# A change to a kernel

A Trainium2 kernel in raw Bass. Each change is traced through the code before it is run; then its result is given, and at the end why.

## The inputs

From the reference program:

~~~python
D_MODEL = 1024
BATCH = 1
SEQ = 1024
DEPTH = 1
HEAD_DIM = 64
ATTN_GROUPS = ((128, 1), (512, 4), (2048, 16))
HEADS_PER_GROUP = 4
N_ATTN_HEADS = HEADS_PER_GROUP * len(ATTN_GROUPS)
ATTN_WIDTH = N_ATTN_HEADS * HEAD_DIM
ATTN_OUT_WIDTH = HEADS_PER_GROUP * HEAD_DIM
LRU_WIDTH = D_MODEL
LRU_BLOCKS = 16
LRU_BLOCK_WIDTH = LRU_WIDTH // LRU_BLOCKS
LRU_C = 8.0
CONV_WIDTH = 4
N_EXPERTS = 16
CAPACITY_FACTOR = 2
EXPERT_FF = 2 * D_MODEL
ROPE_THETA = 10000.0
NORM_EPS = 1e-6
NEG_INF = -1e30
IN_WIDTH = 3 * ATTN_WIDTH + 2 * LRU_WIDTH + 2 * D_MODEL
IN_SPLITS = (ATTN_WIDTH, 2 * ATTN_WIDTH, 3 * ATTN_WIDTH, 3 * ATTN_WIDTH + LRU_WIDTH,
             3 * ATTN_WIDTH + 2 * LRU_WIDTH, 3 * ATTN_WIDTH + 2 * LRU_WIDTH + D_MODEL)
kernel_name = 'hybrid_dilated_attn_rglru_ec_moe_block'
~~~

The reference program's inputs, by name, type and shape:

~~~text
x: float32 [1, 1024, 1024]
c: float32 [1, 1024]
positions: int32 [1, 1024]
w_ada: float32 [1, 1024, 6144]
b_ada: float32 [1, 6144]
norm1_w: float32 [1, 1024]
w_in: float32 [1, 1024, 6400]
q_norm_w: float32 [1, 12, 64]
k_norm_w: float32 [1, 12, 64]
conv_w: float32 [1, 4, 1, 1024]
conv_b: float32 [1, 1024]
lru_w_a: float32 [1, 2, 16, 64, 64]
lru_b_a: float32 [1, 2, 1024]
lru_w_x: float32 [1, 2, 16, 64, 64]
lru_b_x: float32 [1, 2, 1024]
lru_lambda: float32 [1, 2, 1024]
w_attn_branch: float32 [1, 256, 1024]
w_lru_branch: float32 [1, 1024, 1024]
w_out: float32 [1, 1024, 1024]
norm2_w: float32 [1, 1024]
w_router: float32 [1, 1024, 16]
w_gate: float32 [1, 16, 1024, 2048]
w_up: float32 [1, 16, 1024, 2048]
w_down: float32 [1, 16, 2048, 1024]
~~~

## The kernel

This version passes the check below. Parts that the changes do not touch are left out, as marked.

~~~python
from contextlib import ExitStack
import numpy as np
import concourse.bass as bass
from concourse import mybir
P = 128
F32 = mybir.dt.float32
F32R = mybir.dt.float32r
I32 = mybir.dt.int32
U32 = mybir.dt.uint32
ALU = mybir.AluOpType
ACT = mybir.ActivationFunctionType
AX = mybir.AxisListType
D = 1024
T = 1024
KC = D // P
TT = T // P
HALF = 512
HD = 64
GROUPS = 3
ROWS = 32
# ... lines 21 to 29 left out
RAW = 3
# ... lines 31 to 40 left out
C_ONE = C_ID + P
C_EPS = C_ONE + 1
# ... lines 43 to 54 left out
C_GROUP = C_ROW0 + TT
C_SLOT = C_GROUP + E
# ... lines 57 to 108 left out
class Build:
# ... lines 110 to 114 left out
        self.items = {}
        counts = {"ada": 0, "split": 0, "pe": 0}
        self.freed_by = []
        for kind, n, reader in self.plan:
# ... lines 119 to 134 left out
        self.split_ready = self.sem("split_ready")
        self.pair_done = self.sem("pair_done")
# ... lines 137 to 141 left out
        self.hi = self.sb("hi_ring", [P, 2, D], F32R, ctx)
        self.lo = self.sb("lo_ring", [P, 2, D], F32R, ctx)
# ... lines 144 to 147 left out
    def sem(self, name):
        return self.ctx.enter_context(self.nc.semaphore(name))
# ... lines 150 to 162 left out
        if kind in ("v", "ga", "gl"):
# ... lines 164 to 172 left out
        if kind in ("lru", "vv"):
# ... lines 174 to 177 left out
    def fetch_count(self, sp, total):
        while self.issued < total:
            u = self.issued
            k, m, _ = self.plan[u]
            if u >= RAW:
                group, count = self.freed_by[u - RAW]
# ... lines 184 to 208 left out
        if kind in ("lru", "vv"):
# ... lines 210 to 213 left out
    def shaped(self, ring, kind, slot):
        if kind == "v":
            return ring[:, slot, :].rearrange("p (c n) -> p c n", c=4)
        if kind in ("lru", "vv"):
            return ring[:, slot, :].rearrange("p (c n) -> p c n", c=2)
        if kind == "out":
            return ring[:, slot, :]
        return ring[:, slot, :].rearrange("p (c n) -> p c n", c=KC)
    def split_high(self, act, kind, n, i):
        k = self.items[(kind, n)] + i
        if (kind, n) == ("vv", 2):
            n = 0
        self.arrived(act, kind, n)
        if k >= 2:
            act.wait_ge(self.pair_done, k - 1)
        self.nc.scalar.activation(self.shaped(self.hi, kind, k % 2), self.item(kind, n, i),
                                  ACT.Copy).then_inc(self.hi_ready, 1)
    def split_low(self, dve, kind, n, i):
        k = self.items[(kind, n)] + i
        if (kind, n) == ("vv", 2):
            n = 0
        dve.wait_ge(self.hi_ready, k + 1)
        self.nc.vector.tensor_tensor(self.shaped(self.lo, kind, k % 2), self.item(kind, n, i),
                                     self.shaped(self.hi, kind, k % 2).bitcast(F32),
                                     ALU.subtract).then_inc(self.split_ready, 1)
    def project(self, out2, kind, n, i, moving_hi, moving_lo, halves=(0, 1)):
        k = self.items[(kind, n)] + i
        self.nc.tensor.wait_ge(self.split_ready, k + 1)
        whi, wlo = (self.shaped(r, kind, k % 2) for r in (self.hi, self.lo))
        for half in halves:
            cols = slice(half * HALF, (half + 1) * HALF)
            for c in range(KC):
                for w, a in ((whi, moving_hi), (whi, moving_lo), (wlo, moving_hi)):
                    last = self.nc.tensor.matmul(out2[:, cols], w[:, c, :], a[:, c, cols],
                                                 start=(c == 0 and w is whi and a is moving_hi),
                                                 stop=(c == KC - 1 and w is wlo))
        if 1 in halves:
            last.then_inc(self.pair_done, 1)
        return last
FIRST_COLS, LATER_COLS = slice(0, P), slice(P, T)
class Chain:
    def __init__(self, eng, sem, n=0):
        self.eng, self.sem, self.n = eng, sem, n
# ... lines 257 to 263 left out
def out_low(b, dve, g, n, parts=(0, 1)):
    dve.wait_ge(b.out_hi, n + 1)
    if len(parts) == 2:
        b.nc.vector.tensor_tensor(g.h_lo[:, 2 * n:2 * n + 2, :], b.unit("out", n),
                                  g.h_hi[:, 2 * n:2 * n + 2, :].bitcast(F32), ALU.subtract).then_inc(b.out_read, 1)
# ... lines 269 to 292 left out
        at = 2 * ada_columns(u) + i
        last = b.nc.tensor.matmul(ps_mod[:, at:at + 1], acc[:, u % 2, i * P:(i + 1) * P],
                                  ones_col, start=True, stop=True)
    last.then_inc(acc_free, 1)
def stage_front(b, g):
# ... lines 298 to 303 left out
    with ExitStack() as ctx:
# ... lines 305 to 307 left out
        std_ready, inverted, rstd_hi, rstd_lo = b.sem("qk_std"), b.sem("qk_rstd"), b.sem("rstd_hi"), b.sem("rstd_lo")
        spread_ps, normalised = b.sem("spread_ps"), b.sem("qk_normalised")
        v_ps, v_read, link, mod_ready = b.sem("v_ps"), b.sem("v_read"), b.sem("dve_link"), b.sem("mod_ready")
# ... lines 311 to 317 left out
        h_hi, h_lo, pool_link = b.sem("h_hi"), b.sem("h_lo"), b.sem("pool_link")
# ... lines 319 to 324 left out
        rstd = rot[0:ROWS, :]
        r_split = b.sb("rstd_split", [P, T], F32R, ctx)
        head_rows = b.sb("head_rows", [P, n_heads, HD], F32R, ctx)
        spare = g.v[:, 0:6 * T].rearrange("p (s n) -> p s n", n=T)
        sin, cos, square, turns, raw_qk = (spare[:, 0, :], spare[:, 1, :], spare[:, 2, :], spare[:, 3, :],
                                           spare[:, 4:6, :])
        angle, swapped = rot, turns
# ... lines 332 to 337 stand in the diff
        ps_s = b.ps("ps_headsums", [P, 2, HALF], ctx)
        ps_r = b.ps("ps_spread", [P, HALF], ctx)
        ps_mod = b.ps("ps_mod1", [P, HALF], ctx)
        const, par_a, par_b, mod, cact, acc = g.const, g.par_a, g.par_b, g.mod, g.cact, g.acc
        ps_ada, ps_par = ps_s, ps_r
# ... lines 343 to 353 left out
        halves = [slice(0, HALF), slice(HALF, T)]
# ... lines 355 to 372 left out
        def _(act):
# ... lines 374 to 388 left out
            for t in range(TT):
# ... lines 390 to 394 left out
                nc.scalar.activation(std[:, t:t + 1], ss[:, t:t + 1], ACT.Sqrt, scale=1.0 / D,
                                     bias=const[:, C_EPS:C_EPS + 1]).then_inc(x_std, 1)
            for i in range(2):
                b.split_high(act, "qk", 0, i)
            for t in range(TT // 2, TT):
# ... lines 400 to 402 left out
                for dst, c in ((xt_six[:, 4:6, tile], 0), (xt_two[:, :, tile], 2)):
                    nc.scalar.activation(dst, bank[:, c:c + 2, :], ACT.Copy).then_inc(xt_read_act, 1)
            act.wait_ge(xt_read, dve_reads(TT - 1))
            act.wait_ge(xt_read_act, act_reads(TT - 1))
            for c in range(KC):
                if c == KC - 2:
                    act.wait_ge(folded, 256)
                    act.wait_ge(h_lo, 2)
                    nc.scalar.activation(sin[:, :], angle[:, :], ACT.Sin, scale=const[:, C_SIGN:C_SIGN + 1]).then_inc(trig, 1)
                    nc.scalar.activation(cos[:, :], angle[:, :], ACT.Abs).then_inc(trig, 1)
                    act.wait_ge(trig, 2)
                    nc.scalar.activation(cos[:, :], cos[:, :], ACT.Sin, scale=-1.0,
                                         bias=const[:, C_PI2:C_PI2 + 1]).then_inc(trig, 1)
                act.wait_ge(mod1_ready, c // 2 + 1)
                nc.scalar.activation(g.h_hi[:, c, :], x_t(c), ACT.Identity, scale=mod[:, 8 + c:9 + c],
                                     bias=mod[:, c:c + 1]).then_inc(h_hi, 1)
            b.split_high(act, "qk", 1, 0)
            for j in range(n_qk):
                act.wait_ge(b.pair_done, item(j) + 1)
# ... lines 422 to 426 left out
                nc.scalar.activation(square[:, :], proj_out(j), ACT.Square).then_inc(sq_ready, 1)
                nc.scalar.activation(raw_qk[:, j % 2, :], proj_out(j), ACT.Identity,
                                     scale=par_a[:, w:w + 1]).then_inc(sq_ready, 1)
                if j == 0:
                    for at in (0, ROWS):
                        nc.scalar.activation(head_rows[at:at + ROWS, :, :],
                                             const[at:at + ROWS, C_ID + at:C_ID + at + n_heads].unsqueeze(2).to_broadcast(
                                                 [ROWS, n_heads, HD]), ACT.Copy).then_inc(rstd_hi, 1)
                    nc.scalar.activation(head_rows[2 * ROWS:P, :, :],
                                         const[2 * ROWS:P, C_ID:C_ID + n_heads].unsqueeze(2).to_broadcast(
                                             [P - 2 * ROWS, n_heads, HD]), ACT.Copy).then_inc(rstd_hi, 1)
                    nc.scalar.activation(r_split[2 * ROWS:P, :],
                                         const[2 * ROWS:P, C_ID:C_ID + 1].to_broadcast([P - 2 * ROWS, T]),
                                         ACT.Copy).then_inc(rstd_hi, 1)
# ... lines 441 to 450 left out
            def v0_out(t):
                act.wait_ge(v_ps, t + 1)
                nc.scalar.activation(g.v0[:, t, :], ps_a[:, t % 4, 0:UNIT], ACT.Copy).then_inc(v_read, 1)
            act.wait_ge(rot_read, n_qk)
            for t in range(3):
# ... lines 456 to 470 stand in the diff
                b.split_high(act, "vv", 1, i)
            for t in range(4):
                act.wait_ge(v_ps, V0_TILES + t + 1)
# ... lines 474 to 479 stand in the diff
        @block.gpsimd
        def _(pool):
# ... lines 482 to 498 left out
            for n in range(4):
                for r in range(4):
                    pool.dma_start(angle[ROWS * r:ROWS * (r + 1), n * quarter:(n + 1) * quarter],
                                   compact[ROWS * n:ROWS * (n + 1), :]).then_inc(folded, 16)
        @block.vector
        def _(dve):
# ... lines 505 to 538 left out
            def modulate(c):
                dve.wait_ge(h_hi, c + 1)
                chain(nc.vector.tensor_scalar(x_t(c), x_t(c), mod[:, 8 + c:9 + c], mod[:, c:c + 1], ALU.mult, ALU.add))
                nc.vector.tensor_tensor(g.h_lo[:, c, :], x_t(c), g.h_hi[:, c, :].bitcast(F32), ALU.subtract).then_inc(h_lo, 1)
# ... lines 543 to 562 left out
            for j in range(n_qk):
# ... lines 564 to 569 left out
                if 0 < j < n_qk - 2:
                    b.split_low(dve, "qk", (j + 2) // 2, j % 2)
                elif j:
# ... lines 573 to 580 stand in the diff
            ada_unit(b, dve, chain, 20, acc, g.acc_free, cact)
            def normalise(m):
                j, h = divmod(m, 2)
                dve.wait_ge(spread_ps, m + 1)
                qk, by = place(j)[:, halves[h]], spread[m % 3]
# ... lines 586 to 592 left out
            for k, (r, m, t) in enumerate(vv_steps):
                if V0_TILES - lag + k < n_spread:
                    normalise(V0_TILES - lag + k)
                if (r, m, t) in ((0, 0, 3), (0, 1, 3)):
                    b.split_low(dve, "vv", 1, m)
                if (r, m, t) in ((1, 2, 3), (1, 3, 3)):
# ... lines 599 to 604 stand in the diff
            nc.vector.scalar_tensor_tensor(out=mod[:, 32:40], in0=mod[:, 32:40], scalar=1.0,
                                           in1=par_a[:, A_N2:A_N2 + 8], op0=ALU.add,
                                           op1=ALU.mult).then_inc(mod_ready, 1)
        @block.tensor
        def _(pe):
# ... lines 610 to 617 stand in the diff
                b.arrived(pe, "ada", u)
                if u >= 2:
# ... lines 620 to 656 left out
            def first_two(c):
                pe.wait_ge(h_lo, c + 1)
                for i in range(2):
                    k = item(i)
                    pe.wait_ge(b.split_ready, k + 1)
                    whi, wlo = (b.shaped(r, "qk", k % 2) for r in (b.hi, b.lo))
# ... lines 663 to 666 left out
                    if c == KC - 1:
                        last.then_inc(b.pair_done, 1)
# ... lines 669 to 707 left out
            for part in range(2):
                pe.wait_ge(b.split_ready, k + part + 1)
# ... lines 710 to 713 left out
            for t in range(V0_TILES):
# ... lines 715 to 718 left out
                if t == V0_TILES - 2:
# ... lines 720 to 722 left out
                    first_part.then_inc(b.pair_done, 1)
# ... lines 724 to 726 left out
                if t == V0_TILES - 1:
                    v0_part(t, 1)
                    pe.wait_ge(v_ps, V0_TILES)
                    pe.sem_inc(b.pair_done, 1)
# ... lines 731 to 735 left out
            for k, (r, m, t) in enumerate(vv_steps):
                if t == 0:
                    pe.wait_ge(b.split_ready, vv_item(m) + 1)
                first, final = m == (0, 2)[r], m == vv_last[r]
# ... lines 740 to 751 left out
                if final:
                    last.then_inc(v_ps, 1)
                    if t == 3 and r == 1:
                        pe.wait_ge(v_ps, V0_TILES + 4 * r + 4)
                        pe.sem_inc(b.pair_done, 1)
                elif t == 3 and (r, m) not in ((0, 2), (0, 3)):
                    last.then_inc(b.pair_done, 1)
# ... lines 759 to 761 left out
                    ada_sum(b, pe, {1: 21, 3: 22, 5: 23}[m], acc, g.acc_free, ps_mod, const[:, C_ONE:C_ONE + 1])
def stage_attention(b, g):
# ... lines 764 to 770 stand in the diff
        t_ps, t_read_act, t_read_dve = b.sem("t_ps"), b.sem("t_read_act"), b.sem("t_read_dve")
# ... lines 772 to 777 stand in the diff
        prob_t = [own_t[:, 0, :], own_t[:, 1, :], spare_t[:, 0, :], spare_t[:, 1, :]]
        own0 = b.sb("own0", [P, 2, 2, 2, TT], ctx=ctx)
# ... lines 780 to 783 left out
        ps_s, ps_e = g.ps_proj[:, 0:3, :], g.ps_proj[:, 3, :]
        ps_x, ps_y = (g.ps_proj[:, n:n + 2, :].rearrange("p a n -> p (a n)") for n in (0, 2))
# ... lines 786 to 791 stand in the diff
        row12, row0 = const[:, C_ROW12:C_ROW0], const[:, C_ROW0:C_GROUP]
        spread_bank = lambda h, n: (ps_t, ps_o)[n // 2][:, n % 2, :] if h else ps_e
        block = ctx.enter_context(nc.Block())
        def window(m):
            first, end = max(0, P * m - HD), min(T, P * m + P + HD)
# ... lines 797 to 802 left out
        def _(pe):
            def scores(k):
                h, m = steps[k]
                tile, keys1 = slice(m * P, (m + 1) * P), slice(m // 2 * WINDOW, (m // 2 + 1) * WINDOW)
                at, end, first, last_key = window(m)
# ... lines 808 to 813 left out
                score(0, 2, ps_s[:, 2, 0:P], tile).then_inc(s_ps, 1)
# ... lines 815 to 817 left out
                score(0, 1, ps_s[:, 0, WINDOW:HALF], keys1).then_inc(s_ps, 1)
                pe.wait_ge(s_ps, 3 * k + 1)
                score(1, 2, ps_s[:, 2, P:2 * P], tile).then_inc(s_ps, 1)
            def transpose(u):
# ... lines 822 to 828 left out
                for n in range(2, 5):
                    last = nc.tensor.transpose(flat_t[:, n * P:(n + 1) * P], prob[:, u % SCORED, n * P:(n + 1) * P], ident)
                last.then_inc(t_ps, 1)
            def values(k):
                h, m = steps[k]
                heads = [slice((2 * h + s) * HD, (2 * h + s + 1) * HD) for s in range(2)]
                pe.wait_ge(t_read_act, 2 * k + 2)
                pe.wait_ge(t_read_dve, 2 * k + 2)
                if k >= 2:
                    pe.wait_ge(o_read, k - 1)
                tiles = [(g.v0[:, m + n, :], rows) for n, (_, *rows) in enumerate(blocks0(m))]
                tiles += [(v, (0, P)) for v in (g.v12[:, 2 * (m // 2), :], g.v12[:, 2 * (m // 2) + 1, :], g.v12[:, m, UNIT:])]
# ... lines 841 to 854 stand in the diff
                nc.tensor.matmul(ps_e[:, WINDOW:WINDOW + P], to12, wide[:, 0, 0:P], start=True, stop=True).then_inc(made, 1)
            def join_spread(h, n):
                pe.wait_ge(fed, 3 * h + 3)
                if h:
# ... lines 859 to 864 stand in the diff
                for i in range(4):
                    for s in range(2):
                        at = s * TT + 4 * (n % 2) + i
                        last = nc.tensor.matmul(spread_bank(h, n)[HD * s:HD * (s + 1), i * P:(i + 1) * P],
                                                by[:, at:at + 1].to_broadcast([P, HD]), ident, start=True, stop=True)
                last.then_inc(made, 1)
            parts = [lambda: join_out(0), lambda: None, lambda: join_back(0)] + [lambda n=n: join_spread(0, n) for n in range(4)]
# ... lines 872 to 877 stand in the diff
                        values(k - 2)
                    transpose(2 * k - 1)
                if 0 <= k - JOIN_AT - 1 < len(parts):
# ... lines 881 to 894 stand in the diff
                h, m = steps[u // 2]
                at, end, _, _ = window(m)
                p = prob[:, u % SCORED, :]
                act.wait_ge(max0, u + 1)
                nc.scalar.activation(p[:, at:end], p[:, at:end], ACT.Exp, scale=-1.0, bias=own0[:, h, 0, u % 2, m:m + 1],
                                     accum_out=own0[:, h, 1, u % 2, m:m + 1])
                act.wait_ge(max12, u + 1)
                nc.scalar.activation(p[:, WINDOW:KEYS], p[:, WINDOW:KEYS], ACT.Exp, scale=-1.0,
                                     bias=own12[:, h, 0, u % 2, m:m + 1],
                                     accum_out=own12[:, h, 1, u % 2, m:m + 1]).then_inc(p_ready, 1)
            def evacuate(u):
                act.wait_ge(t_ps, u + 1)
# ... lines 907 to 912 stand in the diff
            for u in range(n_units):
                softmax(u)
# ... lines 915 to 926 stand in the diff
            def maximum(u):
                h, m = steps[u // 2]
                at, end, _, _ = window(m)
                p, s = prob[:, u % SCORED, :], u % 2
                dve.wait_ge(s_ps, 3 * (u // 2) + 3)
                if u >= SCORED:
                    dve.wait_ge(t_ps, u - SCORED + 1)
# ... lines 934 to 944 left out
                dve.sem_inc(s_read, 1)
# ... lines 946 to 949 left out
                nc.vector.tensor_copy(prob_t[u % 4][:, HALF:KEYS], flat_t[:, HALF:KEYS]).then_inc(t_read_dve, 1)
            def keep(k):
# ... lines 952 to 958 stand in the diff
            two = lambda ap: ap.rearrange("p (q r) -> p q r", q=2)
            def join_out(h):
# ... lines 961 to 964 left out
                dve.sem_inc(fed, 1)
            def join_gap(h):
# ... lines 967 to 977 left out
                dve.sem_inc(gap_ready, 1)
            def join_back(h):
# ... lines 980 to 992 left out
                dve.sem_inc(fed, 1)
            def join_scale(h):
# ... lines 995 to 1002 left out
                dve.sem_inc(fed, 1)
            def join_mix(h, n):
                dve.wait_ge(made, 6 * h + 3 + n)
                dve.wait_ge(o_read, TT * (h + 1))
                cols = slice(n % 2 * HALF, (n % 2 + 1) * HALF)
                if n < 2:
                    nc.vector.tensor_tensor(g.attn_t[:, h, cols], out0(h)[:, cols], spread_bank(h, n), ALU.mult).then_inc(mixed, 1)
                    return
                part = out12(h)[:, cols]
                nc.vector.tensor_tensor(part, part, spread_bank(h, n), ALU.mult).then_inc(mixed, 1)
# ... lines 1013 to 1016 left out
            for k in range(len(steps) + 1):
# ... lines 1018 to 1023 left out
                if k:
                    evacuate(2 * k - 1)
# ... lines 1026 to 1032 stand in the diff
                    parts[k - JOIN_AT - 1]()
            keep(len(steps) - 1)
            join_out(1)
# ... lines 1036 to 1043 stand in the diff
    dve.wait_ge(b.pair_done, b.items[("xy", j)] + 1)
    y = g.area[:, (8 + j % 2) * T:(9 + j % 2) * T]
    w = lambda tap: g.par_b[:, B_CW + KC * tap + j:B_CW + KC * tap + j + 1]
    link(b.nc.vector.tensor_scalar(y, x, w(2), g.par_b[:, B_CB + j:B_CB + j + 1], ALU.mult, ALU.add))
    for tap, dst, src in ((0, y[:, 2:T], x[:, 0:T - 2]), (1, y[:, 1:T], x[:, 0:T - 1]), (3, y[:, 0:T - 1], x[:, 1:T])):
        ins = b.nc.vector.scalar_tensor_tensor(out=dst, in0=src, scalar=w(tap), in1=dst, op0=ALU.mult, op1=ALU.add)
        if tap < 3:
            link(ins)
    ins.then_inc(g.conv_done, 1)
def stage_lru(b, g):
# ... lines 1054 to 1060 stand in the diff
        link_act = b.sem("lru_link_act")
        wg = lambda j: g.acc[:, j % 2, :].rearrange("p (w n) -> p w n", n=P)
        recur, inp, decay, root, xc = (g.area[:, 2 * n * T:2 * (n + 1) * T].rearrange("p (a n) -> p a n", a=2)
# ... lines 1064 to 1068 left out
        c4, c2n, half_bias = b.sb("c4", [P, 16], ctx=ctx), b.sb("c2n", [P, 16], ctx=ctx), b.sb("hb", [P, 32], ctx=ctx)
        ps_x, ps_y = g.ps_proj[:, 0:2, :], g.ps_proj[:, 2:4, :]
        ps_ga, ps_gx = b.ps("ps_gate_a", [P, 2, HALF], ctx), b.ps("ps_gate_x", [P, 2, HALF], ctx)
        flat = lambda t: t[:, :, :].rearrange("p a n -> p (a n)")
# ... lines 1073 to 1075 left out
        F, B = 0, 1
# ... lines 1077 to 1099 left out
        @block.scalar
        def _(act):
# ... lines 1102 to 1108 stand in the diff
                nc.scalar.activation(recur[:, way, :], flat(ps_ga), ACT.Tanh, scale=0.5,
                                     bias=half_bias[:, k:k + 1]).then_inc(sem[tanh], 1)
                if j:
                    act.wait_ge(sem[last_read], j)
                nc.scalar.activation(inp[:, way, :], flat(ps_gx), ACT.Tanh, scale=0.5,
                                     bias=half_bias[:, 16 + k:17 + k]).then_inc(sem[tanh], 1)
# ... lines 1115 to 1127 stand in the diff
                    b.split_high(act, "xy", j + 2, i)
                elif j + 2 == KC:
                    b.split_high(act, "ga", 0, i)
                elif i == 0:
                    b.split_high(act, "gl", 0, 0)
            for j in range(KC):
# ... lines 1134 to 1137 left out
                if j + 1 == KC:
                    act.wait_ge(sem["lru_done"], KC - 1)
                    act.wait_ge(b.pair_done, b.items[("ga", 0)] + 1)
                    nc.scalar.activation(g.gate(0), flat(ps_x), ACT.Tanh, scale=0.5).then_inc(g.gate_tanh, 1)
                for way in (F, B):
                    nc.scalar.activation(root[:, way, :], root[:, way, :], ACT.Sqrt).then_inc(sem["sqrt"], 1)
# ... lines 1144 to 1146 left out
            act.wait_ge(b.pair_done, b.items[("ga", 0)] + 2)
            nc.scalar.activation(g.third_gate, flat(ps_y), ACT.Tanh, scale=0.5).then_inc(g.gate_tanh, 1)
        @block.vector
        def _(dve):
            link = g.dve_chain = Chain(dve, g.dve_chain.sem, g.dve_chain.n)
            def conv_of(j):
                if j >= 2:
                    dve.wait_ge(sem["lru_done"], j - 1)
                conv(b, g, dve, link, j, flat(ps_x))
            def before_root(j, way, tanh):
# ... lines 1157 to 1171 stand in the diff
            link(nc.vector.reciprocal(s, s))
            link(nc.vector.tensor_tensor(s, e, s, ALU.mult))
            link(nc.vector.tensor_tensor(s2, s, s, ALU.mult))
            link(nc.vector.tensor_scalar(q, s2, 1.0 / 17, None, ALU.mult))
            for n in (15, 13, 11, 9, 7, 5, 3):
                link(nc.vector.scalar_tensor_tensor(out=q, in0=q, scalar=1.0 / n, in1=s2, op0=ALU.add, op1=ALU.mult))
            link(nc.vector.scalar_tensor_tensor(out=q, in0=q, scalar=1.0, in1=s, op0=ALU.add, op1=ALU.mult))
            link(nc.vector.tensor_scalar(q, q, 2.0, None, ALU.mult))
            link(nc.vector.tensor_scalar(s, par[:, B_LAM:B_LAM + 16], -1.0, 0.0, ALU.mult, ALU.max))
            link(nc.vector.tensor_tensor(q, q, s, ALU.add))
            link(nc.vector.tensor_scalar(c4[:, :], q, -4.0, None, ALU.mult))
# ... lines 1183 to 1189 stand in the diff
                elif j + 2 == KC:
                    b.split_low(dve, "ga", 0, i)
                elif i == 0:
                    b.split_low(dve, "gl", 0, 0)
            for j in range(KC):
                if j + 1 < KC:
                    conv_of(j + 1)
                next_item(j, 0)
# ... lines 1198 to 1209 stand in the diff
                    b.split_low(dve, "gl", 0, 1)
                dve.wait_ge(sem["scan_f"], j + 1)
                link(nc.vector.tensor_tensor(h, h, inp[:, B, :], ALU.add))
                dve.wait_ge(sem["gelu_done"], j + 1)
                nc.vector.tensor_tensor(g.lru_t[:, j, :], g.lru_t[:, j, :], h, ALU.mult).then_inc(sem["lru_done"], 1)
        @block.tensor
        def _(pe):
# ... lines 1217 to 1225 left out
            def second_gate(chunks):
                k = b.items[("ga", 0)] + 1
                pe.wait_ge(b.split_ready, k + 1)
                whi, wlo = (b.shaped(ring, "ga", k % 2) for ring in (b.hi, b.lo))
                for c in chunks:
                    for h in range(2):
                        cols = slice(h * HALF, (h + 1) * HALF)
                        for m, (w, a) in enumerate(((whi, g.h_hi), (whi, g.h_lo), (wlo, g.h_hi))):
                            last = nc.tensor.matmul(ps_y[:, h, :], w[:, c, :], a[:, c, cols],
                                                    start=(c == 0 and m == 0), stop=(c == KC - 1 and m == 2))
                    if c == KC - 1:
                        last.then_inc(b.pair_done, 1)
# ... lines 1238 to 1251 stand in the diff
                pe.wait_ge(sem["tanh_f"], 2 * j + 2)
                gates(j, B, "gates_b")
# ... lines 1254 to 1258 left out
def merge_parts(b, g, ctx):
# ... lines 1260 to 1275 left out
    flat = lambda t: t[:, :, :].rearrange("p a n -> p (a n)")
# ... lines 1277 to 1286 left out
    def piece_free(eng, k):
        if k >= 2 and k % 2 == 0:
            eng.wait_ge(piece_done, k // 2)
        elif k >= 2:
            eng.wait_ge(b.pair_done, lru_item(k - 2) + 1)
    def leave(eng, step, banks, copy):
        o, h = steps[step]
        for n in banks:
            if n < 3:
                eng.wait_ge(step_ps, 3 * step + n + 1)
            else:
                eng.wait_ge(b.pair_done, lru_item(KC * step + KC - 1) + 1)
            copy(g.merged[:, 4 * o + n, h * HALF:(h + 1) * HALF], ps_b[:, n, :])
    def merge_sync(sp):
        b.fetch_count(sp, len(b.plan))
    def merge_scalar(act):
        copy = lambda dst, src: nc.scalar.activation(dst, src, ACT.Copy).then_inc(left_act, 1)
        def tanh(p):
            act.wait_ge(b.pair_done, item(p) + 1)
            if p >= 4:
                act.wait_ge(merged_done, 2 * (p // 4) - 1 + p % 2)
            for cols in (FIRST_COLS, LATER_COLS) if p == n_gates - 1 else (slice(0, T),):
                nc.scalar.activation(gate(p)[:, cols], gate_out(p)[:, cols], ACT.Tanh, scale=0.5).then_inc(gate_tanh, 1)
        for k in range(n_pieces):
# ... lines 1311 to 1315 left out
            nc.scalar.activation(piece_hi[:, k % 2, :], piece(k), ACT.Copy).then_inc(piece_hi_ready, 1)
# ... lines 1317 to 1379 left out
        def add(c, cols=slice(0, T), part=0):
# ... lines 1381 to 1434 left out
    def merge_tensor(pe):
        b.project(gate_out(3), *gate_of(3), g.h_hi, g.h_lo, halves=(1,))
        for k in range(n_pieces):
# ... lines 1438 to 1441 left out
            whi, wlo = (b.shaped(r, "lru", lru_item(k) % 2)[:, c % 2, :] for r in (b.hi, b.lo))
# ... lines 1443 to 1481 left out
        whi, wlo = (b.shaped(r, "gl", k % 2) for r in (b.hi, b.lo))
# ... lines 1483 to 1497 left out
def out_parts(b, g, ctx, out, h2_dram):
# ... lines 1499 to 1504 left out
    sem = {n: b.sem("out_" + n) for n in names}
# ... lines 1506 to 1513 left out
    part, group_sum = b.sb("router_part", [P, P], ctx=ctx), g.const[:, C_GROUP:C_SLOT]
# ... lines 1515 to 1521 left out
    const, mod = g.const, g.mod
# ... lines 1523 to 1569 left out
    def out_scalar(act):
        def row(r):
            act.wait_ge(sem["rows_ps"], ROW_ORDER.index(r) + 1)
            for h, bank in enumerate(row_banks(r)):
                nc.scalar.activation(rows(r)[:, h * HALF:(h + 1) * HALF], bank, ACT.Copy,
                                     scale=0.5 if r == 0 else 1.0).then_inc(sem["rows_ready"], 1)
# ... lines 1576 to 1602 left out
        def square(t, h):
            act.wait_ge(sem["x1_ready"], 2 * t + h + 1)
            nc.scalar.activation(squares[:, col_half(h)], x1[:, t % 2, col_half(h)], ACT.Square,
                                 accum_out=stat[:, t % 2, 3 * h:3 * h + 1]).then_inc(sem["square"], 1)
        for t in range(TT):
# ... lines 1608 to 1612 left out
            act.wait_ge(sem["square"], 2 * t + 2)
            act.wait_ge(sem["mean_of"], t + 1)
            nc.scalar.activation(stat[:, t % 2, 1:2], stat[:, t % 2, 3:4], ACT.Sqrt, scale=1.0 / D,
                                 bias=stat[:, t % 2, 4:5]).then_inc(sem["std"], 1)
# ... lines 1617 to 1641 left out
        pool.dma_start(token, d["const"][:, C_TOKEN:C_ALL]).then_inc(sem["token_in"], 16)
# ... lines 1643 to 1655 left out
        chain = g.dve_chain = Chain(dve, g.dve_chain.sem, g.dve_chain.n)
# ... lines 1657 to 1689 left out
                    dve.wait_ge(sem["square"], 2 * t + 1)
# ... lines 1691 to 1725 left out
        chain(nc.vector.scalar_tensor_tensor(out=picked_out, in0=ranks, scalar=slot, in1=token, op0=ALU.is_equal,
                                             op1=ALU.mult, accum_out=token_f[:, :]))
# ... lines 1728 to 1843 left out
TURNS = {2: 0, 4: 1, 7: 2, 8: "x", 9: 3}
# ... lines 1845 to 1857 left out
    kind, q = TILES[t]
# ... lines 1859 to 1865 left out
def stage_experts(b, g, out, h2_dram, before):
    nc, d = b.nc, b.dram
    with ExitStack() as ctx:
# ... lines 1869 to 1876 left out
        h_hi, h_lo = b.sb("moe_h_hi", [P, 4, 4, P], F32R, ctx), b.sb("moe_h_lo", [P, 4, 4, P], F32R, ctx)
# ... lines 1878 to 1900 left out
        at = {name: t for t, name in enumerate(TILES)}
# ... lines 1902 to 1933 left out
        def _(act):
# ... lines 1935 to 1940 left out
            def turn(count, what):
                src, hi, _ = turn_view(what)
# ... lines 1943 to 1957 left out
            def expert(e, first=False, last=False):
                turns = FIRST_TURNS if first else TURNS
                for t, (kind, q) in enumerate(TILES):
                    if first and t == CHOICE_AFTER:
                        sorted_lists()
                    if t in turns and not (last and turns[t] == "x"):
                        count = turns_before(e, turns[t], first) + 1
# ... lines 1965 to 2211 left out
        g.const = b.sb("const", [P, C_END])
# ... lines 2213 to 2220 left out
        g.area = flat_tiles[:, ring_end:]
        g.h_hi, g.h_lo = b.sb("h_hi", [P, KC, T], F32R), b.sb("h_lo", [P, KC, T], F32R)
# ... lines 2223 to 2232 left out
            g.attn_t = b.sb("attn_t", [P, 2, T], ctx=mixer)
# ... lines 2234 to 2247 left out
            g.lru_t = b.sb("lru_t", [P, KC, T], ctx=mixer)
# ... lines 2249 to 2269 left out
~~~

## The check

Each version is built for the chip and then run in the instruction-level simulator with its race detector on. The run must end, and the outputs must be finite and agree with the reference within bounds. A version can fail by a data race, a semaphore race, a deadlock, NaN or inf, wrong values, a read of memory that it has not written, or a refusal by the build. The simulator fills memory that was never written with NaN and refuses most reads of bytes that still belong to an earlier tile. The race detector takes semaphore waits and drains, with what follows from them, as order. Queue order serves between TensorE's matmuls and transposes, except in the row-tile case below; on another engine it does not order a compute instruction's write after an earlier compute instruction's read, whatever the distance. It also counts as data races, when nothing orders them, two engines on one PSUM bank and 32-partition quadrant, reads included; two matmuls from different row tiles of one tiling mode into one bank and quadrant; and two Pool instructions in which different Q7 cores both read or both write the same 16 partitions, the cores being counted from each operand's start partition. A wait on an engine's compute instruction covers its earlier compute instructions. Most reads of SBUF or PSUM bytes last written under another tensor's name are refused, padding included.

## Change 1, to the kernel above

~~~diff
--- before.py
+++ after.py
@@ -332,6 +332,7 @@
         quarter = T // 4
         pos, less, whole, compact = (g.attn_t[:, 0, n * quarter:(n + 1) * quarter] for n in range(4))
         pos = pos.bitcast(I32)
+        head_std = g.attn_t[:, 1, 0:quarter]
         xt_six, xt_two = spare[:, 0:6, :], g.k_rest[:, 0:2, :]
         x_t = lambda c: xt_six[:, c, :] if c < 6 else xt_two[:, c - 6, :]
         ps_a = b.ps("ps_proj", [P, 4, HALF], ctx)
@@ -456,15 +457,14 @@
                 v0_out(t)
             act.wait_ge(rotated, n_qk)
             act.wait_ge(sum_done, n_qk)
-            for h in range(2):
-                nc.scalar.activation(rstd[:, halves[h]], ps_s[ROWS * h:ROWS * (h + 1), h, :], ACT.Sqrt,
-                                     bias=const[0:ROWS, C_EPS:C_EPS + 1]).then_inc(std_ready, 1)
+            nc.scalar.activation(head_std, ps_s[:, 0, 0:quarter], ACT.Sqrt,
+                                 bias=const[:, C_EPS:C_EPS + 1]).then_inc(std_ready, 1)
             for t in range(3, V0_TILES):
                 if t == V0_TILES - 2:
                     b.split_high(act, "vv", 0, 0)
                 v0_out(t)
                 if t == lag - 4:
-                    act.wait_ge(inverted, 1)
+                    act.wait_ge(inverted, 4)
                     nc.scalar.activation(r_split[0:ROWS, :], rstd[:, :], ACT.Copy).then_inc(rstd_hi, 1)
             b.split_high(act, "vv", 0, 1)
             for i in range(2):
@@ -474,6 +474,7 @@
                 nc.scalar.activation(g.v12[:, t, :], ps_a[:, t, :], ACT.Copy).then_inc(v_read, 1)
             for i in range(2):
                 b.split_high(act, "vv", 2, i)
+            b.split_high(act, "xy", 0, 0)
             for t in range(4):
                 act.wait_ge(v_ps, V0_TILES + 4 + t + 1)
                 nc.scalar.activation(g.v12[:, 4 + t, :], ps_a[:, t, :], ACT.Copy).then_inc(v_read, 1)
@@ -573,8 +574,11 @@
                     b.split_low(dve, "v", 0, j % 2)
                 ada_unit(b, dve, chain, 8 + j, acc, g.acc_free, cact)
             rotate(n_qk - 1)
-            dve.wait_ge(std_ready, 2)
-            nc.vector.reciprocal(rstd[:, :], rstd[:, :]).then_inc(inverted, 1)
+            dve.wait_ge(std_ready, 1)
+            for n in range(4):
+                nc.vector.reciprocal(rstd[:, n * quarter:(n + 1) * quarter],
+                                     head_std[ROWS * n:ROWS * (n + 1), :]).then_inc(inverted, 1)
+            dve.wait_ge(inverted, 4)
             dve.wait_ge(rstd_hi, 5)
             nc.vector.tensor_tensor(r_split[ROWS:2 * ROWS, :], rstd[:, :], r_split[0:ROWS, :].bitcast(F32), ALU.subtract).then_inc(rstd_lo, 1)
             dve.wait_ge(rotated, n_qk)
@@ -599,6 +603,7 @@
                     b.split_low(dve, "vv", 2, m - 2)
                 if (r, m, t) in ((0, 0, 1), (0, 2, 1), (1, 4, 1)):
                     ada_unit(b, dve, chain, {0: 21, 2: 22, 4: 23}[m], acc, g.acc_free, cact)
+            b.split_low(dve, "xy", 0, 0)
             dve.wait_ge(g.acc_free, 24)
             chain(nc.vector.tensor_tensor(mod[:, 16:48], ps_mod[:, 16:48], par_a[:, A_BADA + 16:A_BADA + 48],
                                           ALU.add))
@@ -610,8 +615,9 @@
             def head_sums(j):
                 pe.wait_ge(sq_ready, 2 * j + 1)
                 at = C_SEL + ROWS - 2 - 2 * j
-                for h in range(2):
-                    last = nc.tensor.matmul(ps_s[ROWS * h:ROWS * (h + 1), h, :], const[:, at:at + ROWS], square[:, halves[h]],
+                for n in range(4):
+                    last = nc.tensor.matmul(ps_s[ROWS * n:ROWS * (n + 1), 0, 0:quarter], const[:, at:at + ROWS],
+                                            square[:, n * quarter:(n + 1) * quarter],
                                             start=(j == 0), stop=(j == n_qk - 1))
                 last.then_inc(sum_done, 1)
             def ada_rows(u):
@@ -764,7 +770,11 @@
     nc = b.nc
     steps = [(h, m) for h in range(2) for m in range(TT)]
     n_units = 2 * len(steps)
-    SCORED, JOIN_AT, SPLIT_AT = 3, TT, (5, 11)
+    SCORED, JOIN_AT = 3, TT
+    SPLIT_AT = {5: (0, 1), 19: (1, 0)}
+    FILL = [10, 8, 5, 5, 5, 5, 5, 5, 6, 6, 6, 6, 0, 8, 8, 8]
+    HALF_FILL = 3 * KC
+    LEAVE_AT = {14: 0, 15: 1, 23: 2}
     with ExitStack() as ctx:
         s_ps, s_read = b.sem("s_ps"), b.sem("s_read")
         max0, max12, p_ready = b.sem("max0_ready"), b.sem("max12_ready"), b.sem("p_ready")
@@ -772,6 +782,7 @@
         pv_done, o_read = b.sem("pv_done"), b.sem("o_read")
         fed, made, gap_ready, gap_exp = b.sem("join_fed"), b.sem("join_made"), b.sem("join_gap"), b.sem("join_exp")
         mixed = b.sem("join_mixed")
+        fill_done, fill_out = b.sem("fill_done"), b.sem("fill_out")
         prob = b.sb("prob", [P, SCORED, KEYS], ctx=ctx)
         own_t = b.sb("prob_t", [P, 2, KEYS], ctx=ctx)
         spare_t = b.raw[:, b.order[("xy", 2)] % RAW, 0:2 * KEYS].rearrange("p (s n) -> p s n", s=2)
@@ -786,6 +797,9 @@
         ps_t = b.ps("ps_t", [P, 2, HALF], ctx)
         ps_o = b.ps("ps_o", [P, 2, HALF], ctx)
         const = g.const
+        out_of = lambda k: ps_o[:, 0, k % 2 * 2 * P:(k % 2 + 1) * 2 * P]
+        fill_bank = lambda part: ps_e if part == 1 else ps_o[:, 1, :]
+        fill_place = lambda part: g.area[:, (6, 4)[part // 2] * T + part % 2 * HALF:(6, 4)[part // 2] * T + (part % 2 + 1) * HALF]
         flat_t = ps_t[:, :, :].rearrange("p a n -> p (a n)")
         ident = const[:, C_ID:C_ID + P]
         to0, to12 = const[:, C_TO0:C_TO12], const[:, C_TO12:C_ROW12]
@@ -841,14 +855,34 @@
                 for n, (v, (first, end)) in enumerate(tiles):
                     for s in range(2):
                         at = 0 if n < 2 else P
-                        last = nc.tensor.matmul(ps_o[HD * s:HD * (s + 1), k % 2, at:at + P], v[first:end, heads[s]],
+                        last = nc.tensor.matmul(out_of(k)[HD * s:HD * (s + 1), at:at + P], v[first:end, heads[s]],
                                                 prob_t[(2 * k + s) % 4][first:end, n * P:(n + 1) * P],
                                                 start=n in (0, 2), stop=n in (1, 4))
                 last.then_inc(pv_done, 1)
+            def fill(first, count):
+                for i in range(first, first + count):
+                    part, at = divmod(i, HALF_FILL)
+                    k = b.items[("xy", 0)] + part // 2
+                    if at == 0:
+                        pe.wait_ge(b.split_ready, k + 1)
+                        if part >= 2:
+                            pe.wait_ge(fill_out, (1, 3)[part - 2])
+                    c, m = divmod(at, 3)
+                    whi, wlo = (b.shaped(r, "xy", k % 2) for r in (b.hi, b.lo))
+                    w, a = ((whi, g.h_hi), (whi, g.h_lo), (wlo, g.h_hi))[m]
+                    last = nc.tensor.matmul(fill_bank(part), w[:, c, :], a[:, c, part % 2 * HALF:(part % 2 + 1) * HALF],
+                                            start=(at == 0), stop=(at == HALF_FILL - 1))
+                    if at == HALF_FILL - 1:
+                        last.then_inc(fill_done, 1)
+                        if part % 2:
+                            pe.wait_ge(fill_done, part + 1)
+                            pe.sem_inc(b.pair_done, 1)
             def join_out(h):
                 pe.wait_ge(fed, 3 * h + 1)
                 if h:
                     pe.wait_ge(mixed, 4)
+                else:
+                    pe.wait_ge(fill_out, 2)
                 nc.tensor.matmul(ps_e[:, 0:WINDOW], to0, wide[:, 0, :], start=True, stop=True).then_inc(made, 1)
             def join_back(h):
                 pe.wait_ge(fed, 3 * h + 2)
@@ -859,6 +893,7 @@
                     pe.wait_ge(t_read_act, n_units)
                     pe.wait_ge(t_read_dve, n_units)
                     pe.wait_ge(o_read, len(steps))
+                    pe.wait_ge(fill_out, 4)
                 elif n:
                     pe.wait_ge(mixed, n)
                 by = small[:, 5 + n // 2, :]
@@ -872,6 +907,7 @@
             for k in range(len(steps) + 1):
                 if k < len(steps):
                     scores(k)
+                    fill(sum(FILL[:k]), FILL[k])
                 if k:
                     transpose(2 * k - 2)
                     if k >= 2:
@@ -881,14 +917,13 @@
                     parts[k - JOIN_AT - 1]()
             values(len(steps) - 1)
             pe.wait_ge(s_read, n_units)
-            b.project(ps_x, "xy", 0, 0, g.h_hi, g.h_lo, (0,))
+            b.project(ps_x, "xy", 1, 0, g.h_hi, g.h_lo, (0,))
             join_out(1)
-            b.project(ps_x, "xy", 0, 0, g.h_hi, g.h_lo, (1,))
+            b.project(ps_x, "xy", 1, 0, g.h_hi, g.h_lo, (1,))
             join_back(1)
-            b.project(ps_y, "xy", 0, 1, g.h_hi, g.h_lo, (0,))
+            b.project(ps_y, "xy", 1, 1, g.h_hi, g.h_lo, (0,))
             for n in range(4):
                 join_spread(1, n)
-            b.project(ps_y, "xy", 0, 1, g.h_hi, g.h_lo, (1,))
         @block.scalar
         def _(act):
             def softmax(u):
@@ -907,6 +942,11 @@
                 if u >= 4:
                     act.wait_ge(pv_done, u // 2 - 1)
                 nc.scalar.activation(prob_t[u % 4][:, 0:HALF], ps_t[:, 0, :], ACT.Copy).then_inc(t_read_act, 1)
+            def leave(part):
+                act.wait_ge(fill_done, part + 1)
+                if part == 0:
+                    act.wait_ge(s_ps, 3 * TT)
+                nc.scalar.activation(fill_place(part), fill_bank(part), ACT.Copy).then_inc(fill_out, 1)
             def join_gap(h):
                 act.wait_ge(gap_ready, h + 1)
                 nc.scalar.activation(small[:, 2, :], small[:, 2, :], ACT.Exp).then_inc(gap_exp, 1)
@@ -915,12 +955,15 @@
                 if u:
                     evacuate(u - 1)
                 if u in SPLIT_AT:
-                    b.split_high(act, "xy", 0, SPLIT_AT.index(u))
+                    b.split_high(act, "xy", *SPLIT_AT[u])
+                if u in LEAVE_AT:
+                    leave(LEAVE_AT[u])
                 if u == 2 * (JOIN_AT + 2):
                     join_gap(0)
             evacuate(n_units - 1)
+            leave(3)
+            b.split_high(act, "xy", 1, 1)
             join_gap(1)
-            b.split_high(act, "xy", 1, 0)
         @block.vector
         def _(dve):
             chain = g.dve_chain = Chain(dve, g.dve_chain.sem, g.dve_chain.n)
@@ -952,7 +995,7 @@
                 h, m = steps[k]
                 dve.wait_ge(pv_done, k + 1)
                 both = g.area[:, 0:4 * T].rearrange("p (n t) -> p n t", t=T)[:, h::2, :]
-                nc.vector.tensor_copy(both[:, :, m * P:(m + 1) * P], ps_o[:, k % 2, 0:2 * P].rearrange("p (n q) -> p n q", n=2)
+                nc.vector.tensor_copy(both[:, :, m * P:(m + 1) * P], out_of(k).rearrange("p (n q) -> p n q", n=2)
                                       ).then_inc(o_read, 1)
             by_tile = lambda ap: ap.rearrange("p (t r) -> p t r", t=TT)
             there, top, gaps, dens, total, scale, scale12 = (small[:, n, :] for n in range(7))
@@ -1026,7 +1069,7 @@
                     if k >= 2:
                         keep(k - 2)
                 if 2 * k - 1 in SPLIT_AT:
-                    b.split_low(dve, "xy", 0, SPLIT_AT.index(2 * k - 1))
+                    b.split_low(dve, "xy", *SPLIT_AT[2 * k - 1])
                 if k == JOIN_AT:
                     join_out(0)
                 if 0 <= k - JOIN_AT - 1 < len(parts):
@@ -1036,8 +1079,9 @@
             join_gap(1)
             join_back(1)
             join_scale(1)
-            conv(b, g, dve, chain, 0, ps_x)
-            b.split_low(dve, "xy", 1, 0)
+            b.split_low(dve, "xy", 1, 1)
+            dve.wait_ge(fill_out, 2)
+            conv(b, g, dve, chain, 0, g.area[:, 6 * T:7 * T])
             for n in range(4):
                 join_mix(1, n)
 def conv(b, g, dve, link, j, x):
@@ -1054,7 +1098,7 @@
     nc, d = b.nc, b.dram
     with ExitStack() as ctx:
         names = ["gate_in0", "gate_in1", "crossed0", "crossed1", "gates_f", "gates_b",
-                 "tanh_f", "tanh_b", "half_tanh", "ix", "sqrt", "w_f", "w_b", "u_f", "u_b",
+                 "tanh_f", "tanh_b", "ix", "sqrt", "weighted", "driven",
                  "scan_f", "lru_done", "gelu_done", "lam_exp", "decay"]
         sem = {n: b.sem("lru_" + n) for n in names}
         sem["conv_done"] = g.conv_done
@@ -1102,7 +1146,7 @@
             link = Chain(act, link_act)
             def gelu(j):
                 act.wait_ge(b.pair_done, item(j, 1) + 1)
-                nc.scalar.activation(g.lru_t[:, j, :], flat(ps_y), ACT.Gelu_apprx_tanh).then_inc(sem["gelu_done"], 1)
+                nc.scalar.activation(g.lru_t[:, j, :], flat(ps_y) if j else g.area[:, 4 * T:5 * T], ACT.Gelu_apprx_tanh).then_inc(sem["gelu_done"], 1)
             def direction(j, way, gates, tanh, last_read):
                 k = KC * way + j
                 act.wait_ge(sem[gates], j + 1)
@@ -1115,13 +1159,11 @@
                 act.wait_ge(sem[tanh], 2 * j + 1)
                 link(nc.scalar.activation(decay[:, way, :], recur[:, way, :], ACT.Exp, scale=c4[:, k:k + 1],
                                           bias=c4[:, k:k + 1]))
-                nc.scalar.activation(root[:, way, :], recur[:, way, :], ACT.Tanh, scale=c2n[:, k:k + 1],
-                                     bias=c2n[:, k:k + 1]).then_inc(sem["half_tanh"], 1)
-                act.wait_ge(sem["half_tanh"], 2 * j + way + 1)
+                link(nc.scalar.activation(root[:, way, :], recur[:, way, :], ACT.Tanh, scale=c2n[:, k:k + 1],
+                                          bias=c2n[:, k:k + 1]))
             link(nc.scalar.activation(small[:, 0, :], par[:, B_LAM:B_LAM + 16], ACT.Abs))
             nc.scalar.activation(small[:, 0, :], small[:, 0, :], ACT.Exp, scale=-1.0).then_inc(sem["lam_exp"], 1)
             gelu(0)
-            b.split_high(act, "xy", 1, 1)
             act.wait_ge(sem["decay"], 1)
             def next_item(j, i):
                 if j + 2 < KC:
@@ -1157,15 +1199,15 @@
                 dve.wait_ge(sem[tanh], 2 * j + 2)
                 nc.vector.scalar_tensor_tensor(out=inp[:, way, :], in0=inp[:, way, :], scalar=1.0,
                                                in1=xc[:, j % 2, :], op0=ALU.add, op1=ALU.mult).then_inc(sem["ix"], 1)
-            def after_root(j, way, w, u):
+            def after_root(j, way):
                 dve.wait_ge(sem["sqrt"], 2 * j + way + 1)
                 nc.vector.scalar_tensor_tensor(out=root[:, way, :], in0=decay[:, way, :], scalar=1.0,
-                                               in1=root[:, way, :], op0=ALU.add, op1=ALU.mult).then_inc(sem[w], 1)
-                dve.wait_ge(sem[w], j + 1)
+                                               in1=root[:, way, :], op0=ALU.add, op1=ALU.mult).then_inc(sem["weighted"], 1)
+                dve.wait_ge(sem["weighted"], 2 * j + way + 1)
                 dve.wait_ge(sem["ix"], 2 * j + way + 1)
                 nc.vector.scalar_tensor_tensor(out=inp[:, way, :], in0=inp[:, way, :], scalar=0.5,
-                                               in1=root[:, way, :], op0=ALU.mult, op1=ALU.mult).then_inc(sem[u], 1)
-                dve.wait_ge(sem[u], j + 1)
+                                               in1=root[:, way, :], op0=ALU.mult, op1=ALU.mult).then_inc(sem["driven"], 1)
+                dve.wait_ge(sem["driven"], 2 * j + way + 1)
             e, s, s2, q = (small[:, n, :] for n in range(4))
             dve.wait_ge(sem["lam_exp"], 1)
             link(nc.vector.tensor_scalar(s, e, 2.0, None, ALU.add))
@@ -1183,7 +1225,6 @@
             link(nc.vector.tensor_scalar(c2n[:, :], q, 2.0, None, ALU.mult))
             nc.vector.tensor_scalar(half_bias[:, :], par[:, B_BA:B_BA + 32], 0.5, None,
                                     ALU.mult).then_inc(sem["decay"], 1)
-            b.split_low(dve, "xy", 1, 1)
             def next_item(j, i):
                 if j + 2 < KC:
                     b.split_low(dve, "xy", j + 2, i)
@@ -1198,12 +1239,12 @@
                 before_root(j, F, "tanh_f")
                 next_item(j, 1)
                 before_root(j, B, "tanh_b")
-                after_root(j, F, "w_f", "u_f")
+                after_root(j, F)
                 h = xc[:, j % 2, :]
                 dve.wait_ge(sem["ix"], 2 * j + 2)
                 nc.vector.tensor_tensor_scan(h, decay[:, F, :], inp[:, F, :], 0.0, ALU.mult,
                                              ALU.add).then_inc(sem["scan_f"], 1)
-                after_root(j, B, "w_b", "u_b")
+                after_root(j, B)
                 back = inp[:, B, ::-1]
                 link(nc.vector.tensor_tensor_scan(back, decay[:, B, ::-1], back, 0.0, ALU.mult, ALU.add))
                 if j + 1 == KC:
@@ -1238,14 +1279,18 @@
             for j in range(KC):
                 kind, n = ("xy", j + 1) if j + 1 < KC else ("ga", 0)
                 pe.wait_ge(sem["conv_done"], j + 1)
-                b.project(flat(ps_x), kind, n, 0, g.h_hi, g.h_lo)
+                if j:
+                    b.project(flat(ps_x), kind, n, 0, g.h_hi, g.h_lo)
                 pe.wait_ge(sem[f"gate_in{j % 2}"], 64 * (j // 2 + 1))
                 pe.wait_ge(sem[f"crossed{j % 2}"], 32 * (j // 2 + 1))
                 if j:
                     pe.wait_ge(sem["tanh_b"], 2 * j)
                 gates(j, F, "gates_f")
-                pe.wait_ge(sem["gelu_done"], j + 1)
-                if j + 1 < KC:
+                if j:
+                    pe.wait_ge(sem["gelu_done"], j + 1)
+                if j == 0:
+                    b.project(flat(ps_y), kind, n, 1, g.h_hi, g.h_lo, (1,))
+                elif j + 1 < KC:
                     b.project(flat(ps_y), kind, n, 1, g.h_hi, g.h_lo)
                 else:
                     second_gate(range(0, 2))
~~~

### Trace

1. The diff, hunk by hunk.
- Front: new name `head_std` in `g.attn_t[:, 1, 0:quarter]`.
- Front ACT: one Sqrt from `ps_s[:, 0, 0:quarter]`; the `inverted` wait goes from 1 to 4.
- Front ACT and DVE: split of ("xy",0,0) added; four reciprocals.
- Front PE: `head_sums` writes four quadrants of bank 0 of `ps_s`.
- Attention: `SPLIT_AT`, `FILL`, `LEAVE_AT`; semaphores `fill_done`, `fill_out`.
- `out_of(k)` puts both values slots in `ps_o[:, 0]`; `fill_bank` is `ps_e` or `ps_o[:, 1]`; `fill_place` is in `g.area`.
- PE: `fill`, waits on `fill_out`, tail projections move to item ("xy",1), last half removed.
- ACT: `leave`, split of ("xy",1,1). DVE: `keep` reads `out_of(k)`, conv 0 reads `g.area[6T:7T]`.
- LRU: semaphores merged, `gelu(0)` reads `g.area[4T:5T]`, splits removed, j = 0 projections changed.

2. Head sums. Each matmul writes 32 partitions by 256 columns at partition 32n. The Trainium skill (PSUM) states that groups in different quadrants of one bank are independent, so `start=(j == 0)` on each is sound. All four read full-height operands, so they are column tiles of one row tile. The Sqrt follows `act.wait_ge(sum_done, n_qk)`; `std_ready` reaches 1 and DVE waits for 1. The reciprocals raise `inverted` to 4, and both waiters ask for 4. `head_std` lies in plane 1 of `attn_t`, apart from `pos..compact` in plane 0, and is written before it is read. Each reciprocal has one input starting at 0, 32, 64 or 96 over 32 partitions. This place closes.

3. Fill counts. `FILL` sums to 10, 18, 23, 28, 33, 38, 43, 48, 54, 60, 66, 72, 72, 80, 88, 96, which is 4 × 24. Part 0 ends in k = 3, part 1 in k = 7, part 2 runs k = 8..11, part 3 runs k = 13..15. Part 2 waits for `fill_out` 1 (leave(0) at u = 14, needing `s_ps` 24 from scores(7), issued earlier). Part 3 at k = 13 waits for 3 (leave(2) at u = 23, needing scores(11), transpose(22) at k = 12 and part 2). No cycle appears here. `join_out(0)` at k = 9 waits for `fill_out` 2 before reusing `ps_e`.

4. Ring slots. With K = items[("xy",0)], part 2 needs `split_ready` K+2, split at u = 5. The split of K+2 at u = 19 waits for `pair_done` K+1, raised after part 1 in k = 7. The split of K+3 waits for K+2, raised after part 3. PE's project of K+3 follows `join_back(1)`, and `split_low` follows `join_scale(1)`, which needs only earlier PE work. The counts agree.

5. Both values slots in one bank. Before the change `ps_o[..., k % 2, ...]` gave even and odd k separate banks. Now `out_of(k)` is columns 0..255 for even k and 256..511 for odd k, both in `ps_o[:, 0]`, one 2 KiB bank. Accumulation first: inside values(k), group n = 0,1 finishes before n = 2 starts, and s = 0 and s = 1 use quadrants 0-1 and 2-3. A `start` clears bits and not data, so the neighbour's finished values survive.

6. Is the read of slot k ordered with the write of slot k+1? `keep(k)` waits `dve.wait_ge(pv_done, k + 1)` and reads `out_of(k)` on all 128 partitions. `values(k+1)` waits for `t_read_act` and `t_read_dve` at 2k+4 and for `o_read` at k. `o_read` at k covers keep(0..k-1) only, so this wait does not order keep(k). The order could still come through `t_read_dve`, if keep(k) stands on DVE before the evacuate that raises it to 2k+4, which is evacuate(2k+3), since a wait on an engine's compute instruction covers its earlier compute instructions.

7. The DVE loop, trip i: the printed tail is `if k: evacuate(2 * k - 1)`, one unprinted context line, then `if k >= 2: keep(k - 2)`. So keep(i-2) follows evacuate(2i-1). With k = i-2, evacuate(2k+3) is evacuate(2i-1): it stands just before keep(k), not after it.
- k = 0: trip 2 runs evacuate(3), then keep(0). values(1) needs `t_read_dve` 4, given by evacuate(3), and `o_read` 0 (no wait, as 1 < 2). keep(0) is not covered.
- k = 7: evacuate(17), then keep(7); values(8) waits for `t_read_dve` 18 and `o_read` 7, that is keep(6).
- k = 14: evacuate(31), then keep(14); values(15) waits for 32 and `o_read` 14.

8. Other PE waits ahead of values(k+1). PE trip i runs scores(i), fill, transpose(2i-2), values(i-2), transpose(2i-1). values(1) stands in trip 3, after scores(3) and transpose(4). The waits of `scores` and `transpose` are left out in part, as is the head of the DVE loop. These could bring order: transpose(4) overwrites `ps_t`, read by evacuate(3), which precedes keep(0). It also reads probabilities from softmax(4), which waits for `max0` and `max12` at 5, raised by maximum(4). The deciding question is whether maximum(4) stands before or after keep(0).

9. Position of maximum(4). maximum(u) needs `s_ps` 3(u//2)+3, so scores(2), and `t_ps` u-2 = 2. `steps[u // 2]` and the loop over `len(steps) + 1` trips place the maxima of step i in trip i; the calls sit in the left-out lines, and in the printed order trip 2 ends with evacuate(3) and keep(0). With maximum(4) and maximum(5) in trip 2 ahead of keep(0), transpose(4) gives no cover. scores(3) overwrites `ps_s`, read by maximum(4) and maximum(5), also trip 2. One context line between evacuate and keep is unprinted and precedes keep as well. No printed line orders keep(0) before values(1).

10. The reverse order does not hold either: keep(0) waits only for `pv_done` 1, raised by values(0) in PE trip 2. In time, evacuate(3) follows transpose(3), after values(0), so keep(0) runs right as PE passes scores(3), fill and transpose(4). The Trainium skill (PSUM) states that a TensorE write and a VectorE read on one bank and quadrant collide even at disjoint columns. The check counts this pair without regard to timing. The old separate banks made `o_read` at k-1 sufficient; the shared bank needs k.

11. Remaining places. `leave` reads bank 1 of `ps_o` on ACT while values use bank 0: distinct banks. leave(0) writes `area[6T:6.5T]` after `s_ps` 24; what occupies `area[4T:7T]` earlier is left out. `gelu(0)` waits for `pair_done` K+2 and follows leave(3) on the same engine, with later linked waits between them covering the write. LRU counts `2 * j + way + 1` run 1, 2 at j = 0 and 15, 16 at j = 7, matching F-then-B order. Two semaphores are added and three net removed.

12. Weighing. The front stage closes, counts agree and no deadlock appears. The first fault is forecast at keep(0) against values(1) on `ps_o[:, 0]`, a DVE read and a PE write on one bank with no printed order, repeated for each k. The residual doubt is an ordering wait in the left-out lines. The forecast is a data race.

Verdict before the run: it fails with a data race (chance of passing: 17 in 100).

### Result

The version failed with a data race.

~~~text
PsumBankConflict: PSUM bank conflict (core 0): PE WRITE(ps_o) and the earlier DVE READ(ps_o) both use PSUM bank 6, partitions 0-31, and nothing orders them: the earlier instruction is DVE instruction #323 and engine PE is only synchronized with DVE instructions through #322.
Prior Instruction I-3699 : DVE TensorCopy wait:S[pv_done]>=1 out=[dt.float32@tiles_set+6144:[[16384, 128], [2048, 2], [1, 128]]] in=[dt.float32@ps_o_set:[[1024, 128], [1, 256]]]  update:S[o_read]++1
Current Instruction I-2642 :  PE Matmult wait:S[t_read_dve]>=4 out=[dt.float32@ps_o_set+256:[[1024, 64], [1, 128]]] in=[dt.float32@tiles_set+4096:[[16384, 128], [1, 128]], dt.float32@v_set+256:[[6400, 128], [1, 64]]] start_tensor_calc=True stop_tensor_calc=False tile_size=(128, 64) tile_position=(0, 0) 
  Fi
~~~

## Trying a fix

Steps 5 to 7 found this: bank 6 is `ps_o[:, 0]`, DVE #323 is keep(0), reading columns 0..255, and I-2642 is values(1), writing from column 256 after `t_read_dve` 4, which reaches only #322. values(k) must wait for keep(k-1), that is `o_read` k. The message is cut.

~~~diff
--- before.py
+++ after.py
@@ -849,6 +849,6 @@
                 pe.wait_ge(t_read_act, 2 * k + 2)
                 pe.wait_ge(t_read_dve, 2 * k + 2)
-                if k >= 2:
-                    pe.wait_ge(o_read, k - 1)
+                if k:
+                    pe.wait_ge(o_read, k)
                 tiles = [(g.v0[:, m + n, :], rows) for n, (_, *rows) in enumerate(blocks0(m))]
                 tiles += [(v, (0, P)) for v in (g.v12[:, 2 * (m // 2), :], g.v12[:, 2 * (m // 2) + 1, :], g.v12[:, m, UNIT:])]
~~~

keep(k-1) raises `o_read` to k, so every values(k) write now follows the last DVE read of the shared bank. No cycle appears: keep(k-1) stands in DVE trip k+1 and needs values(k-1) and transpose(2k+1), both in PE trip k+1, while values(k) stands in trip k+2. No space is added. The remaining risk is a second fault hidden behind the first, in the area reuse by `leave` or the changed LRU start, where lines are left out. Chance of passing: 77 in 100.

The patched version passed the check.

The run confirms that `if k:` with `pe.wait_ge(o_read, k)` removes the conflict with no deadlock and no second fault; the patched version was not run on a chip. The patch cures the fault and gives up only the overlap of keep(k-1) with the writes of values(k). The forecast's "`values(k)` stands in trip k+2" fails for k = 15: `values(len(steps) - 1)` follows the loop. No other printed place needs mending.

## Why change 1 failed

The deciding rule is stated by the check and by the Trainium skill (PSUM): two engines on one bank and quadrant collide even at disjoint columns. Before the change `ps_o[..., k % 2, ...]` gave each parity its own bank, so `o_read` at k-1 covered the last reader of the bank being written.

On a chip, an overlap raises `PSUM_COLLISION` (status 1004) and can give the reader wrong data; whether the two overlap in time there is not run.

The trace in hindsight. Steps 5 to 7 decided it, and step 10 already named the count that the wait needs. Step 7 is false in "one unprinted context line", and step 9 repeats it: by the line numbers `evacuate(2 * k - 1)` is line 1025 and `if k >= 2:` is line 1026, so nothing stands between them; the conclusion is unharmed. Step 11 is false of part 1 in "`leave` reads bank 1 of `ps_o`": leave(1) reads `ps_e`, which is also not the bank of values. Its "three net removed" holds for the LRU stage: five names go (`half_tanh`, `w_f`, `w_b`, `u_f`, `u_b`) and two come (`weighted`, `driven`); with `fill_done` and `fill_out` the whole change removes one. Step 9 rested on left-out lines for where maximum(4) sits; the run bears out its conclusion that nothing there orders the pair. Steps 8 and 11 also leaned on unprinted lines; the patched version keeps the `g.area` moves and passed, so the check found no fault in them.

To carry over. When a change packs two alternating PSUM slots into one bank on the same quadrants, recount the producer's wait against the most recent reader on another engine of that bank and quadrant, not of the slot: a double-buffer wait of `k - 1` must become `k`, unless another wait already covers that read.
